# A change to a kernel

A Trainium2 kernel in Tile. Each change is traced through the code before it is run; then its result is given, and at the end why.

## The inputs

From the reference program:

~~~python
D_MODEL = 1024
BATCH = 1
SEQ = 512
DEPTH = 2
D_MIX = D_MODEL
D_SGU = D_MIX // 2
SGU_GROUPS = 4
SGU_GROUP_DIM = D_SGU // SGU_GROUPS
CHUNK = 128
D_ATTN = D_MIX - D_SGU
N_HEADS = 4
HEAD_DIM = D_ATTN // N_HEADS // 2
V_HEAD_DIM = 2 * HEAD_DIM
ROT_DIM = HEAD_DIM // 4
ROPE_THETA = 500000.0
Q_BLOCK = 128
D_FF = 2816
CONV_WIDTH = 3
EPS = 1e-6
D_IN = 2 * D_SGU + 3 * D_ATTN
kernel_name = "hybrid_sgu_diffattn_convffn"
_first_inputs = setup_inputs
_narrow_inputs = setup_inputs
~~~

The reference program's inputs, by name, type and shape:

~~~text
x: float32 [1, 512, 1024]
positions: int32 [1, 512]
attn_norm: float32 [2, 1024]
w_in: float32 [2, 1024, 2560]
sgu_v_norm: float32 [2, 512]
sgu_w_spatial: float32 [2, 4, 128, 128]
sgu_b_spatial: float32 [2, 4, 128]
lambda_q1: float32 [2, 64]
lambda_k1: float32 [2, 64]
lambda_q2: float32 [2, 64]
lambda_k2: float32 [2, 64]
subln_gain: float32 [2, 128]
w_out: float32 [2, 1024, 1024]
ffn_norm: float32 [2, 1024]
w_up: float32 [2, 1024, 5632]
conv_w: float32 [2, 3, 5632]
conv_b: float32 [2, 5632]
w_down: float32 [2, 2816, 1024]
final_norm: float32 [1024]
~~~

## The kernel

This version passes the check below. Parts that the changes do not touch are left out, as marked.

~~~python
import math
from collections import deque
from contextlib import ExitStack
from functools import partial
import numpy as np
import concourse.bass as bass
import concourse.tile as tile
from concourse import mybir
from concourse._compat import with_exitstack
from concourse.masks import make_identity
F32 = mybir.dt.float32
F32R = mybir.dt.float32r
BF16 = mybir.dt.bfloat16
I32 = mybir.dt.int32
AF = mybir.ActivationFunctionType
ALU = mybir.AluOpType
PSUM = bass.MemoryType.PSUM
P = 128
S = 512
D = 1024
KD = D // P
NT = S // P
DEPTH = 2
D_SGU = 512
NG = 4
NH = 4
HD = 64
ROT = 16
HALF = ROT // 2
D_FF = 2816
NF = D_FF // P
EPS = 1e-6
THETA = 500000.0
FF_SPLIT = (12, 10)
HEAD_LATE = 6
MIX_AT = (9, 10, 12, 13)
NEG = -1e30
C_AN = 0
C_FN = C_AN + DEPTH * KD
C_LN = C_FN + DEPTH * KD
C_CW = C_LN + KD
C_CB = C_CW + DEPTH * 2 * NF * 3
C_SL = C_CB + DEPTH * 2 * NF
C_VN = C_SL + DEPTH
N_PAR = C_VN + DEPTH * NG
def _pieces():
    out, rest = [], 2.0 * math.pi
    for _ in range(4):
        e = math.floor(math.log2(rest))
        q = 2.0 ** (e - 11)
        c = math.floor(rest / q) * q
        out.append(c)
        rest -= c
    return out
TWO_PI = _pieces()
MAGIC = 1.5 * 2.0**23
@with_exitstack
def trunk(ctx: ExitStack, tc, a, out):
    nc = tc.nc
    pool = lambda name, bufs, **kw: ctx.enter_context(tc.tile_pool(name=name, bufs=bufs, **kw))
    cp = pool("cp", 1)
    wp = pool("wp", 3)
# ... lines 63 to 67 left out
    ps_mm = pool("ps_mm", 4, space=PSUM)
    ps_sc = pool("ps_sc", 2, space=PSUM)
    ps_tr = pool("ps_tr", 2, space=PSUM)
    def slot(name):
        return sp.tile([P, S], F32R, tag="s", name=name)
    def fslot(name):
        return sp.tile([P, S], F32, tag="s", name=name)
    def tmp(name, n=S):
        return tp.tile([P, 514], F32, tag="t", name=name)[:, :n]
    def mm_bank(name):
        return ps_mm.tile([P, S], F32, tag="mm", name=name)
    def tr_bank(name):
        return ps_tr.tile([P, S], F32, tag="tr", name=name)
    pinned = [False]
    last = {}
    order = mybir.DependencyInfo(mybir.DependencyClass.NoSync, mybir.DependencyReason.DATA)
    def pin(i):
        if pinned[0]:
            i = i.ins
            if i.engine in last:
                tc.add_manual_dep(i, last[i.engine], order, reason="order")
            last[i.engine] = i.name
    class Ordered:
        def __init__(self, engine):
            self.engine = engine
        def __getattr__(self, op):
            return lambda *args, **kw: pin(getattr(self.engine, op)(*args, **kw))
    pe, act, dve, gps = Ordered(nc.tensor), Ordered(nc.scalar), Ordered(nc.vector), Ordered(nc.gpsimd)
    mm, transpose = pe.matmul, pe.transpose
    hT = [cp.tile([P, S], F32, tag=f"hT{m}", name=f"hT{m}") for m in range(KD)]
    par = cp.tile([P, N_PAR], F32, name="par")
    nc.scalar.dma_start(out=par[:, :C_CW], in_=a["par"][:, :C_CW])
    warm = cp.tile([P, 1], F32, name="warm")
    dve.memset(warm, 0.0)
    act.activation(warm, warm, AF.Sin)
    zeros = cp.tile([P, S], BF16, name="zeros")
    nc.vector.memset(zeros, 0.0)
    idle = mm_bank("idle")
    for i in range(9):
        mm(idle, zeros[:, :P], zeros, start=True, stop=True)
    specs = []
    for l in range(DEPTH):
        specs += [a["w_in"][l, c] for c in range(20)]
        specs += [a["w_out"][l, c] for c in range(8)]
        for half in range(2):
            lo = 0 if half == 0 else FF_SPLIT[0] // 2
            hi = lo + FF_SPLIT[half] // 2
            specs += [a["w_up"][l, c] for c in range(4 * lo, 4 * hi)]
            for c in range(4):
                w = a["w_dn%d" % half][l, c]
                specs += [w[:, k * 256 : min(k + 4, FF_SPLIT[half]) * 256] for k in range(0, FF_SPLIT[half], 4)]
    loaded = []
    AHEAD = 2
    def block(i):
        while len(loaded) <= min(i + AHEAD, len(specs) - 1):
            j = len(loaded)
            n = specs[j].shape[-1]
            if j >= len(specs) - 6:
                loaded.append(kept(j, n))
                continue
            raw = wp.tile([P, 1024], F32, tag="raw", name=f"raw{j}")[:, :n]
            h = wp.tile([P, 1024], F32R, tag="wh", name=f"wh{j}")[:, :n]
            lo = wp.tile([P, 1024], F32R, tag="wl", name=f"wl{j}")[:, :n]
            if j < KD // 4:
                for k in range(4):
                    m = 4 * j + k
                    c = slice(k * 256, (k + 1) * 256)
                    nc.sync.dma_start(out=hT[m], in_=a["xT"][m])
                    nc.sync.dma_start(out=raw[:, c], in_=specs[j][:, c])
                    if m < 2:
                        dve.tensor_copy(h[:, c], raw[:, c])
                    norm.scaled(m)
                    if m >= 2:
                        act.copy(h[:, c], raw[:, c])
                    dve.tensor_sub(lo[:, c], raw[:, c], h.bitcast(F32)[:, c])
                    if m < 4:
                        norm.squared(m, True)
            else:
                nc.sync.dma_start(out=raw, in_=specs[j])
                act.copy(h, raw)
                mixer = j % (len(specs) // DEPTH) < 28
                eng = gps if mixer and j > 1 or j % 3 == 1 else dve
                eng.tensor_sub(lo, raw, h.bitcast(F32))
            loaded.append((h, lo))
        return loaded[i]
    def kept(j, n):
        raw = wp.tile([P, 1024], F32, tag="raw", name=f"raw{j}")[:, :n]
        nc.sync.dma_start(out=raw, in_=specs[j])
        parts = []
        for o in range(0, n, S):
            h, lo = slot(f"wh{j}_{o}"), slot(f"wl{j}_{o}")
            r = raw[:, o : o + S]
            act.copy(h, r)
            (gps if (o // S + j) % 2 else dve).tensor_sub(lo, r, h.bitcast(F32))
            parts += [(h[:, c : c + 256], lo[:, c : c + 256]) for c in (0, 256)]
        return parts
    nxt = [0]
    def next_block():
        nxt[0] += 1
        return block(nxt[0] - 1)
    def feat_step(banks, x, w, col, first, last):
        (xh, xl), (h, lo) = x, w
        for j, b in enumerate(banks):
            c = slice(col + j * P, col + j * P + P)
            mm(b, h[:, c], xh, start=first, stop=False)
            mm(b, h[:, c], xl, start=False, stop=False)
            mm(b, lo[:, c], xh, start=False, stop=last)
    def feat_gemm(banks, xs):
        for k, x in enumerate(xs):
            if k % 4 == 0:
                w = next_block()
            feat_step(banks, x, w, k % 4 * 256, k == 0, k == len(xs) - 1)
            yield
    def tok_gemm(banks, xs):
        for k, (xh, xl) in enumerate(xs):
            if k % 4 == 0:
                h, lo = next_block()
            c = slice(k % 4 * 256, (k % 4 + 1) * 256)
            last = k == len(xs) - 1
            for t in range(NT):
                ts = slice(t * P, (t + 1) * P)
                o = banks[t // 2][:, t % 2 * 256 : t % 2 * 256 + 256]
                mm(o, xh[:, ts], h[:, c], start=k == 0 and t % 2 == 0, stop=False)
                mm(o, xh[:, ts], lo[:, c], start=False, stop=False)
                mm(o, xl[:, ts], h[:, c], start=False, stop=last and t % 2 == 1)
            yield
    def run(steps, n=None):
        for i, _ in enumerate(steps):
            if due:
                due.popleft()()
            if i + 1 == n:
                break
    due = deque()
    def nothing():
        pass
    def flush():
        while due:
            due.popleft()()
    ident = cp.tile([P, P], F32, name="ident")
    make_identity(nc, ident)
    mask = cp.tile([P, S], F32, name="mask")
    gps.memset(mask, 0.0)
    gps.affine_select(
        out=mask[:, S - P :], in_=mask[:, S - P :], compare_op=ALU.is_ge, fill=NEG,
        base=0, pattern=[[-1, P]], channel_multiplier=1,
    )
    CT = cp.tile([P, S], F32, name="CT")
    ST = cp.tile([P, S], F32, name="ST")
    wides = []
    def rotary_tables():
        W = NT * HALF
        posf = sm.tile([P, NT], F32, tag="posf", name="posf", bufs=1)
        v = nc.vector
        v.tensor_copy(posf, posi)
        T = lambda n: sm.tile([P, W], F32, tag=n, name=n, bufs=1)
        r = T("rr")
        v.tensor_tensor(
            out=r.rearrange("p (t f) -> p t f", f=HALF),
            in0=posf.unsqueeze(2).to_broadcast([P, NT, HALF]),
            in1=invf.unsqueeze(1).to_broadcast([P, NT, HALF]),
            op=ALU.mult,
        )
        def turns(name, unit):
            k = T(name)
            v.tensor_scalar(k, r, 1.0 / (2.0 * math.pi) / unit, MAGIC, op0=ALU.mult, op1=ALU.add)
            v.tensor_scalar(k, k, MAGIC, unit, op0=ALU.subtract, op1=ALU.mult)
            return k
        def less(k, c):
            v.scalar_tensor_tensor(r, k, -TWO_PI[c], r, op0=ALU.mult, op1=ALU.add)
        k1 = turns("k1", 2.0**24)
        less(k1, 0)
        less(k1, 1)
        k2 = turns("k2", 2.0**12)
        less(k2, 0)
        less(k1, 2)
        less(k2, 1)
        k3 = turns("k3", 1.0)
        less(k3, 0)
        less(k3, 1)
        less(k2, 2)
        less(k3, 2)
        less(k1, 3)
        less(k2, 3)
        k4 = turns("k4", 1.0)
        less(k4, 0)
        less(k4, 1)
        less(k4, 2)
        v.tensor_scalar(r, r, math.pi, -math.pi, op0=ALU.min, op1=ALU.max)
        cs = T("cs")
        v.tensor_scalar(cs, r, -1.0, None, op0=ALU.mult)
        v.tensor_tensor(out=cs, in0=cs, in1=r, op=ALU.max)
        v.tensor_scalar(cs, cs, -1.0, math.pi / 2, op0=ALU.mult, op1=ALU.add)
        sn = T("sn")
        nc.scalar.activation(sn, r, AF.Sin)
        nc.scalar.activation(cs, cs, AF.Sin)
        for nm, src, dst, fill in (("c", cs, CT, 1.0), ("s", sn, ST, 0.0)):
            wide = tp.tile([P, 514], F32, tag="t", name=f"wide{nm}")[:, :S]
            nc.gpsimd.memset(wide, fill)
            w5 = wide.rearrange("p (t c x f) -> p t c x f", t=NT, c=2, f=HALF)
            s3 = src.rearrange("p (t f) -> p t f", f=HALF)
            for c in range(2):
                if nm == "c":
                    v.tensor_copy(w5[:, :, c, 0, :], s3)
                else:
                    v.tensor_scalar(w5[:, :, c, 0, :], s3, -1.0, None, op0=ALU.mult)
                v.tensor_copy(w5[:, :, c, 1, :], s3)
            wides.append((nm, wide, dst))
    def rotary_turn():
        for nm, wide, dst in wides:
            bank = tr_bank(f"rot{nm}")
            for t in range(NT):
                transpose(bank[:, t * P : (t + 1) * P], wide[:, t * P : (t + 1) * P], ident)
            dve.tensor_copy(dst, bank)
    SHUF = [(i + HALF if i < HALF else i - HALF if i < ROT else i) for i in range(32)]
    def rsqrt(x, n, name):
        y = sm.tile([P, n], F32, tag=f"rs{n}", name=name, bufs=4)
        t = sm.tile([P, n], F32, tag=f"rt{n}", name=f"{name}t", bufs=2)
        v = nc.vector
        v.tensor_scalar(y.bitcast(I32), x.bitcast(I32), -0.5, 1597463007.0, op0=ALU.mult, op1=ALU.add)
        v.tensor_scalar(x, x, -0.5, None, op0=ALU.mult)
        for _ in range(3):
            v.tensor_mul(t, x, y)
            v.tensor_mul(t, t, y)
            v.scalar_tensor_tensor(y, t, 1.5, y, op0=ALU.add, op1=ALU.mult)
        return y
    class Norm:
        def __init__(self, tag, gcol):
            self.tag, self.gcol = tag, gcol
            self.acc = lp.tile([P, S], F32, tag="acc", name=f"acc_{tag}", bufs=1)
            self.parts = []
        def feed(self, m):
            self.scaled(m)
            self.squared(m)
        def scaled(self, m):
            g = par[:, self.gcol + m : self.gcol + m + 1]
            h = slot(f"gh{m}_{self.tag}")
            lo = slot(f"gl{m}_{self.tag}")
            act.activation(h, hT[m], AF.Identity, scale=g)
            dve.scalar_tensor_tensor(lo, hT[m], g, h.bitcast(F32), op0=ALU.mult, op1=ALU.subtract)
            self.parts.append((h, lo))
        def squared(self, m, on_pool=False):
            sq = self.acc if m == 0 else tmp(f"sq{m}_{self.tag}")
            if on_pool:
                gps.tensor_mul(sq, hT[m], hT[m])
            else:
                act.activation(sq, hT[m], AF.Square)
            if m > 0:
                (dve if m == KD - 1 or m > 4 and self.tag == "a0" else gps).tensor_add(self.acc, self.acc, sq)
        def sums(self):
            bank = tr_bank(f"ss_{self.tag}")
            for t in range(NT):
                transpose(bank[:, t * P : (t + 1) * P], self.acc[:, t * P : (t + 1) * P], ident)
            ss = sm.tile([P, NT], F32, tag="ss", name=f"ss_{self.tag}", bufs=2)
            dve.reduce_sum(ss, bank.rearrange("p (t d) -> p t d", t=NT), axis=mybir.AxisListType.X)
            nc.vector.tensor_scalar(ss, ss, 1.0 / D, EPS, op0=ALU.mult, op1=ALU.add)
            self.rcol = rsqrt(ss, NT, f"rcol_{self.tag}")
        def rows(self):
            rb = tr_bank(f"sr_{self.tag}")
            for t in range(NT):
                transpose(
                    rb[:, t * P : (t + 1) * P], self.rcol[:, t : t + 1].to_broadcast([P, P]), ident
                )
            self.rstd = lp.tile([P, S], F32, tag="rstd", name=f"rstd_{self.tag}")
            nc.scalar.copy(self.rstd, rb)
    def split(name, src, eng=None):
        h, lo = slot(f"{name}h"), slot(f"{name}l")
        act.copy(h, src)
        (eng or dve).tensor_sub(lo, src, h.bitcast(F32))
        return h, lo
    posi = sm.tile([P, NT], I32, tag="posi", name="posi", bufs=1)
    nc.scalar.dma_start(out=posi, in_=a["pos"])
    invf = sm.tile([P, HALF], F32, tag="invf", name="invf", bufs=1)
    nc.scalar.dma_start(out=invf, in_=a["invf"].partition_broadcast(P))
    norm = Norm("a0", C_AN)
    pinned[0] = True
    block(0)
    for m in range(4, KD):
        norm.squared(m)
    rotary_tables()
    nc.sync.dma_start(out=par[:, C_CW:], in_=a["par"][:, C_CW:])
    for l in range(DEPTH):
        lam_init = 0.8 - 0.6 * float(np.exp(-0.3 * l))
        xs = norm.parts
        lamv = tmp(f"lamv{l}", 4 * HD).rearrange("p (v d) -> p v d", d=HD)
        nc.sync.dma_start(out=lamv, in_=a["lam"][l].rearrange("(v d) -> v d", d=HD).partition_broadcast(P))
        bsb = lp.tile([P, NG, P], F32, tag="bsb", name=f"bsb{l}")
        nc.sync.dma_start(out=bsb, in_=a["b_s"][l].partition_broadcast(P))
        wsp = tmp(f"wsp{l}").rearrange("p (g q) -> p g q", g=NG)
        nc.sync.dma_start(out=wsp, in_=a["w_sT"][l])
        def small():
            lpr = sm.tile([P, 2, HD], F32, tag="lpr", name=f"lpr{l}", bufs=1)
            dve.tensor_mul(lpr, lamv[:, 0::2, :], lamv[:, 1::2, :])
            lsum = sm.tile([P, 2], F32, tag="lsum", name=f"lsum{l}", bufs=1)
            dve.reduce_sum(lsum, lpr, axis=mybir.AxisListType.X)
            act.activation(lsum, lsum, AF.Exp)
            nlam = sm.tile([P, 1], F32, tag="nlam", name=f"nlam{l}", bufs=2)
            dve.tensor_sub(nlam, lsum[:, 1:2], lsum[:, 0:1])
            dve.tensor_scalar(nlam, nlam, -lam_init, None, op0=ALU.add)
            sgain = sm.tile([P, 1], F32, tag="sgain", name=f"sgain{l}", bufs=2)
            dve.tensor_scalar(sgain, par[:, C_SL + l : C_SL + l + 1], 1.0 - lam_init, None, op0=ALU.mult)
            return nlam, sgain
        ws_h = lp.tile([P, NG, P], F32R, tag="wsh", name=f"wsh{l}")
        ws_l = lp.tile([P, NG, P], F32R, tag="wsl", name=f"wsl{l}")
        def spatial():
            gps.affine_select(
                out=wsp, in_=wsp, compare_op=ALU.is_ge, fill=0.0, base=0,
                pattern=[[0, NG], [1, P]], channel_multiplier=-1,
            )
            act.copy(ws_h, wsp)
            gps.tensor_sub(ws_l, wsp, ws_h.bitcast(F32))
        qs, ks = [None] * NH, [None] * NH
        va = [lp.tile([P, NH, 2, P], F32R, tag=f"va{t}", name=f"va{t}_{l}") for t in range(NT)]
        scale = HD**-0.5
        def rope(banks, store, at, name):
            t1, sh = [None, None], [None, None]
            def turn(j):
                sh[j] = tmp(f"{name}{l}_{at + j}sh")
                dve.stream_shuffle(sh[j], banks[j], SHUF)
                t1[j] = tmp(f"{name}{l}_{at + j}t1")
                dve.tensor_mul(t1[j], banks[j], Cr)
                gps.tensor_mul(sh[j], sh[j], Sr)
                gps.tensor_add(t1[j], t1[j], sh[j])
            def part(j):
                store[at + j] = split(f"{name}{l}_{at + j}", t1[j])
            due.extend([partial(turn, 0), partial(turn, 1), partial(part, 0), partial(part, 1)])
        def queries(hp):
            banks = [mm_bank(f"q{2 * hp + j}_{l}") for j in range(2)]
            yield from feat_gemm(banks, xs)
            rope(banks, qs, 2 * hp, "q")
        def keys(hp):
            banks = [mm_bank(f"k{2 * hp + j}_{l}") for j in range(2)]
            yield from feat_gemm(banks, xs)
            rope(banks, ks, 2 * hp, "k")
        def values(hp):
            banks = [mm_bank(f"va{b}_{hp}_{l}") for b in range(2)]
            yield from tok_gemm(banks, xs)
            def view(t):
                src = banks[t // 2][:, t % 2 * 256 : t % 2 * 256 + 256].rearrange("p (h d) -> p h d", h=2)
                return src, va[t][:, 2 * hp : 2 * hp + 2], norm.rcol[:, t : t + 1]
            def high(t):
                src, dst, r = view(t)
                act.activation(dst[:, :, 0], src, AF.Identity, scale=r)
            def low(t):
                src, dst, r = view(t)
                dve.scalar_tensor_tensor(
                    dst[:, :, 1], src, r, dst.bitcast(F32)[:, :, 0], op0=ALU.mult, op1=ALU.subtract
                )
            due.extend([
                lambda: (high(0), high(1)), lambda: (low(0), low(1), high(2), high(3)), lambda: (low(2), low(3)),
            ])
        vg, us, ya, ys = [None] * 2, [None] * NG, [None] * NH, [None] * NG
        def gate_values(gp):
            banks = [mm_bank(f"vs{b}_{gp}_{l}") for b in range(2)]
            yield from tok_gemm(banks, xs)
            gs = sm.tile([P, 8], F32, tag="gs", name=f"gs{l}_{gp}", bufs=2)
            vts, sqs = [None] * 2, [None] * 2
            r = []
            def gelu(b):
                vts[b] = tmp(f"vs{l}_{gp}_{b}")
                for x in range(2):
                    c = slice(x * 256, x * 256 + 256)
                    t = 2 * b + x
                    act.activation(vts[b][:, c], banks[b][:, c], AF.Gelu_apprx_tanh, scale=norm.rcol[:, t : t + 1])
            def square(b):
                sqs[b] = tmp(f"vq{l}_{gp}_{b}")
                act.activation(sqs[b], vts[b], AF.Square)
            def sums():
                for b in range(2):
                    dve.reduce_sum(
                        gs[:, 4 * b : 4 * b + 4], sqs[b].rearrange("p (x d) -> p x d", d=P), axis=mybir.AxisListType.X
                    )
                nc.vector.tensor_scalar(gs, gs, 1.0 / P, EPS, op0=ALU.mult, op1=ALU.add)
                r.append(rsqrt(gs, 8, f"gr{l}_{gp}"))
            def normed(b):
                v3 = vts[b].rearrange("p (x d) -> p x d", d=P)
                rb = r[0][:, 4 * b : 4 * b + 4].unsqueeze(2).to_broadcast([P, 4, P])
                dve.tensor_tensor(out=v3, in0=v3, in1=rb, op=ALU.mult)
            def parts():
                vg[gp] = [split(f"vg{l}_{gp}_{b}", vts[b]) for b in range(2)]
            due.extend([
                partial(gelu, 0), partial(gelu, 1), lambda: (square(0), square(1)), sums, nothing, nothing,
                lambda: (normed(0), normed(1)), parts,
            ])
        def gates(c):
            banks = [mm_bank(f"u{2 * c + j}_{l}") for j in range(2)]
            yield from feat_gemm(banks, xs)
            def one(j):
                us[2 * c + j] = fslot(f"u{2 * c + j}_{l}")
                dve.tensor_mul(us[2 * c + j], banks[j], norm.rstd)
            due.extend([partial(one, 0), partial(one, 1)])
        def gelu(g):
            act.activation(us[g], us[g], AF.Gelu_apprx_tanh)
# ... lines 460 to 469 left out
            def biased():
                ys[g] = fslot(f"y{l}_{g}")
                dve.scalar_tensor_tensor(
                    ys[g].rearrange("p (c q) -> p c q", c=NT),
                    bm.rearrange("p (c q) -> p c q", c=NT),
                    par[:, C_VN + l * NG + g : C_VN + l * NG + g + 1],
                    bsb[:, g, :].unsqueeze(1).to_broadcast([P, NT, P]),
                    op0=ALU.mult, op1=ALU.add,
                )
            return biased
        def gated(g):
            dve.tensor_mul(ys[g], ys[g], us[g])
            ys[g] = split(f"ys{l}_{g}", ys[g])
        class Head:
            def __init__(self, h):
                self.o = tmp(f"o{l}_{h}")
                self.esum = sm.tile([P, 2, NT], F32, tag="esum", name=f"esum{l}_{h}")
                self.ssq = sm.tile([P, NT], F32, tag="ssq", name=f"ssq{l}_{h}")
        class Unit:
            def __init__(self, h, qt, head):
                self.h, self.qt, self.n, self.head = h, qt, (qt + 1) * P, head
                self.name = f"{l}_{h}_{qt}"
            def scores(self):
                (qh, ql), (kh, kl) = qs[self.h], ks[self.h]
                n = self.n
                qsl = slice(n - P, n)
                bk = [ps_sc.tile([P, S], F32, tag="sc", name=f"sc{self.name}_{c}") for c in range(2)]
                for x, y, st, en in ((qh, kh, True, False), (qh, kl, False, False), (ql, kh, False, True)):
                    for c in range(2):
                        rows = slice(c * HD, (c + 1) * HD)
                        mm(bk[c][:, :n], x[rows, qsl], y[rows, :n], start=st, stop=en)
                self.mn = sm.tile([P, 2], F32, tag="mn", name=f"mn{self.name}")
                self.p = [tmp(f"s{self.name}_{c}") for c in range(2)]
                for c in range(2):
                    dve.tensor_tensor_reduce(
                        out=self.p[c][:, :n], in0=bk[c][:, :n], in1=mask[:, S - n :], op0=ALU.add, op1=ALU.min,
                        scale=-scale, scalar=3e38, accum_out=self.mn[:, c : c + 1],
                    )
            def exps(self):
                n, qt = self.n, self.qt
                for c in range(2):
                    p = self.p[c][:, :n]
                    act.activation(
                        p, p, AF.Exp, bias=self.mn[:, c : c + 1], scale=-1.0,
                        accum_out=self.head.esum[:, c, qt : qt + 1],
                    )
            def difference(self):
                n, qt = self.n, self.qt
                e0, e1 = [self.head.esum[:, c, qt : qt + 1] for c in range(2)]
                p0, p1 = [self.p[c][:, :n] for c in range(2)]
                cf = sm.tile([P, 2], F32, tag="cf", name=f"cf{self.name}")
                nc.vector.reciprocal(cf[:, 0:1], e1)
                nc.vector.scalar_tensor_tensor(cf[:, 1:2], e0, cf[:, 0:1], nlam, op0=ALU.mult, op1=ALU.mult)
                dve.scalar_tensor_tensor(p0, p1, cf[:, 1:2], p0, op0=ALU.mult, op1=ALU.add)
            def turn(self):
                self.bt = tr_bank(f"at{self.name}")
                for kt in range(self.qt + 1):
                    ksl = slice(kt * P, (kt + 1) * P)
                    transpose(self.bt[:, ksl], self.p[0][:, ksl], ident)
            def high(self):
                n = self.n
                self.a = [ap_.tile([P, S], F32R, tag=f"aT{x}", name=f"aT{x}{self.name}") for x in "hl"]
                act.copy(self.a[0][:, :n], self.bt[:, :n])
            def low(self):
                n = self.n
                ah, al = self.a
                dve.tensor_sub(al[:, :n], self.bt[:, :n], ah.bitcast(F32)[:, :n])
            def values(self):
                ah, al = self.a
                qt = self.qt
                self.bo = tr_bank(f"av{self.name}")
                for kt in range(qt + 1):
                    ksl = slice(kt * P, (kt + 1) * P)
                    v = va[kt][:, self.h]
                    mm(self.bo[:, : 2 * P], ah[:, ksl], v.rearrange("p x d -> p (x d)"), start=kt == 0, stop=False)
                    mm(self.bo[:, :P], al[:, ksl], v[:, 0], start=False, stop=kt == qt)
                self.o = self.head.o[:, qt * P : (qt + 1) * P]
            def out(self):
                dve.reduce_sum(self.o, self.bo[:, : 2 * P].rearrange("p (x d) -> p d x", x=2), axis=mybir.AxisListType.X)
            def out_square(self):
                sq = sm.tile([P, P], F32, tag="osq", name=f"osq{self.name}", bufs=2)
                act.activation(sq, self.o, AF.Square, accum_out=self.head.ssq[:, self.qt : self.qt + 1])
            def out_rms(self):
                v, ssq = nc.vector, self.head.ssq
                r0 = sm.tile([P, NT], F32, tag="r0", name=f"r0{self.name}")
                v.reciprocal(r0, self.head.esum[:, 0])
                v.tensor_mul(ssq, ssq, r0)
                v.tensor_mul(ssq, ssq, r0)
                v.tensor_scalar(ssq, ssq, 1.0 / P, EPS, op0=ALU.mult, op1=ALU.add)
                self.r = rsqrt(ssq, NT, f"or{self.name}")
                v.tensor_mul(self.r, self.r, r0)
            def out_norm(self):
                o3 = self.head.o.rearrange("p (t d) -> p t d", t=NT)
                dve.tensor_tensor(out=o3, in0=o3, in1=self.r.unsqueeze(2).to_broadcast([P, NT, P]), op=ALU.mult)
            def out_turn(self):
                self.bt = (mm_bank if self.h < 2 else tr_bank)(f"ot{self.name}")
                for t in range(NT):
                    transpose(self.bt[:, t * P : (t + 1) * P], self.head.o[:, t * P : (t + 1) * P], ident)
            def out_high(self):
                yh, yl = ya[self.h] = slot(f"yah{self.name}"), slot(f"yal{self.name}")
                act.activation(yh, self.bt, AF.Identity, scale=sgain)
            def out_low(self):
                yh, yl = ya[self.h]
                dve.scalar_tensor_tensor(yl, self.bt, sgain, yh.bitcast(F32), op0=ALU.mult, op1=ALU.subtract)
        def products():
            yield from gate_values(0)
            yield from queries(0)
            yield from gate_values(1)
            yield from keys(0)
            yield from values(0)
            yield from queries(1)
            yield from keys(1)
            yield from values(1)
            yield from gates(0)
            yield from gates(1)
            yield from project()
        pairs = []
        def project():
            pairs.extend([mm_bank(f"wo{2 * c + j}_{l}") for j in range(2)] for c in range(2))
            for k0 in range(0, KD, 2):
                w = next_block()
                for c in range(2):
                    for k in (k0, k0 + 1):
                        x = [ya[0], ya[1], ya[2], ys[0], ys[1], ys[2], ys[3], ya[3]][k]
                        feat_step(pairs[c], x, w, (2 * c + k - k0) * 256, k == 0, k == KD - 1)
                        yield
        pinned[0] = True
        last.clear()
        steps = products()
        run(steps, 8)
        due.extend([nothing, nothing])
        run(steps, 2)
        norm.sums()
        run(steps, 3)
        norm.rows()
        run(steps, 2)
        if l == 0:
            rotary_turn()
        Cr, Sr = fslot(f"Cr{l}"), fslot(f"Sr{l}")
        dve.tensor_mul(Cr, CT, norm.rstd)
        dve.tensor_mul(Sr, ST, norm.rstd)
        run(steps, 13)
        spatial()
        run(steps, 12)
        nlam, sgain = small()
        todo = [(h, qt) for h in range(NH) for qt in range(NT)]
        units = []
        biased = []
        def at(i):
            return units[i] if 0 <= i < len(units) else None
        for i in range(len(todo) + 2):
            u0 = None
            u1, u2, u3 = at(i - 1), at(i - 2), at(i - 3)
            ot = at(i - HEAD_LATE)
            if ot and ot.qt < NT - 1:
                ot = None
            if ot:
                ot.out_turn()
# ... lines 628 to 667 left out
            if i < 8:
                run(steps, 1)
            if i == len(todo):
                gated(0)
                gelu(2)
                gelu(3)
        end = units[-1]
        end.out()
        run(steps, 1)
        gated(1)
        end.out_square()
        end.out_rms()
        run(steps, 2)
        gated(2)
        run(steps, 2)
        end.out_norm()
        gated(3)
        run(steps, 1)
        end.out_turn()
        end.out_high()
        end.out_low()
        run(steps)
        flush()
        mixed = [ya[0], ya[1], ya[2], ys[0], ys[1], ys[2], ys[3], ya[3]]
        norm = Norm(f"f{l}", C_FN + l * KD)
        def residual(c, banks):
            for j in range(2):
                m = 2 * c + j
                dve.tensor_add(hT[m], banks[j], hT[m])
                norm.feed(m)
        for c in range(2):
            residual(c, pairs[c])
        for c in range(2, 4):
            banks = [mm_bank(f"wo{2 * c + j}_{l}") for j in range(2)]
            run(feat_gemm(banks, mixed))
            residual(c, banks)
        pinned[0] = False
        xs = norm.parts
        def conv(bank, f, name):
            u = tmp(f"up_{name}", S + 2)
            gps.memset(u[:, 0:2], 0.0)
            dve.tensor_mul(u[:, 2:], bank, norm.rstd)
            w = lambda j: par[:, C_CW + (l * 2 * NF + f) * 3 + j :][:, 0:1]
            b = par[:, C_CB + l * 2 * NF + f :][:, 0:1]
            c = tmp(name)
            act.activation(c, u[:, 0:S], AF.Identity, scale=w(0), bias=b)
            for j in (1, 2):
                dve.scalar_tensor_tensor(c, u[:, j : j + S], w(j), c, op0=ALU.mult, op1=ALU.add)
            return c
        f0 = 0
        last_layer = l == DEPTH - 1
        for half in range(2):
            nf = FF_SPLIT[half]
# ... lines 721 to 757 left out
    H = S // 2
    gain = [par[:, C_LN + m : C_LN + m + 1] for m in range(KD)]
    acc = lp.tile([P, S], F32, tag="acc", name="acc_last")
    def squares(m, cs, n):
        x = hT[m][:, cs]
        sq = acc if m == 0 else tmp(f"sq{m}_{cs.start}", n)
        if n < S and m == KD - 1:
            dve.tensor_mul(sq, x, x)
        else:
            act.activation(sq, x, AF.Square)
        if m > 0:
            (dve if m > 5 else gps).tensor_add(acc[:, cs], acc[:, cs], sq)
        act.activation(x, x, AF.Identity, scale=gain[m])
    for m in range(4):
        squares(m, slice(0, S), S)
    def products(th, c, js, amid=None):
        cs = slice(th * H, th * H + H)
        bank = mm_bank(f"dl{th}_{c}_{js[0]}")
        outs = {j: bank[:, i * H : (i + 1) * H] for i, j in enumerate(js)}
        for k, (xh, xl) in enumerate(acts):
            if amid and k == 2:
                amid()
            xh, xl = xh[:, cs], xl[:, cs]
            last_k = k == len(acts) - 1
            for j in js:
                h, lo = [w[:, j * P : (j + 1) * P] for w in weights[c][k]]
                mm(outs[j], h, xh, start=k == 0 and j == js[0], stop=False)
                mm(outs[j], h, xl, start=False, stop=False)
                mm(outs[j], lo, xh, start=False, stop=last_k and j == js[-1])
        for j in js:
            m = 2 * c + j
            dve.tensor_add(hT[m][:, cs], outs[j], hT[m][:, cs])
            squares(m, cs, H)
    def columns(th):
        bank = tr_bank(f"ss_last{th}")
# ... lines 793 to 795 left out
        ss = sm.tile([P, 2], F32, tag="ss2", name=f"ss_last{th}", bufs=2)
        t = sm.tile([P, 2], F32, tag="st2", name=f"st_last{th}", bufs=2)
        r = sm.tile([P, 2], F32, tag="sr2", name=f"rcol_last{th}", bufs=2)
# ... lines 799 to 801 left out
        xm = sm.tile([P, 2], F32, tag="sm2", name=f"sm_last{th}", bufs=2)
# ... lines 803 to 808 left out
    def result(th, r):
        cs = slice(th * H, th * H + H)
        bank, other = tr_bank(f"sr_last{th}"), mm_bank(f"sc_last{th}")
# ... lines 812 to 814 left out
        rstd = lp.tile([P, H], F32, tag="rstd", name=f"rstd_last{th}")
# ... lines 816 to 837 left out
    result(1, columns(1))
def _block(w, c0, n, k0, nk):
    b = w[k0 * P : (k0 + nk) * P, c0 : c0 + n].reshape(nk, P, n)
    return b.transpose(1, 0, 2).reshape(P, nk * n)
def _feat(w, c0):
    return [_block(w, c0, 256, k, 4) for k in range(0, KD, 4)]
def _cols(v):
    return v.reshape(v.shape[0] // P, P, *v.shape[1:]).swapaxes(0, 1)
# ... lines 846 to 852 left out
        win.append([b for c in (o_v, o_q, o_v + 256, o_k, o_a, o_q + 256, o_k + 256, o_a + 256, 0, 256) for b in _feat(w, c)])
        wo = w_out[l].reshape(KD, P, D)[[4, 5, 6, 0, 1, 2, 3, 7]].reshape(D, D)
        part = lambda c, k, n: _block(wo, 256 * c, 256, k, n)
        both = lambda k: np.concatenate([part(0, k, 2), part(1, k, 2)], axis=1)
        wout.append([both(k) for k in (0, 2, 4, 6)] + [b for c in (2, 3) for b in _feat(wo, 256 * c)])
        wup.append([b for c in range(NF // 2) for o in (0, D_FF) for b in _feat(w_up[l], o + 256 * c)])
        wd0.append([_block(w_dn[l], 256 * c, 256, 0, n0) for c in range(4)])
        wd1.append([_block(w_dn[l], 256 * c, 256, n0, n1) for c in range(4)])
    par = np.concatenate(
        [_cols(i["attn_norm"][l]) for l in range(DEPTH)]
        + [_cols(i["ffn_norm"][l]) for l in range(DEPTH)]
        + [_cols(i["final_norm"])]
        + [_cols(np.ascontiguousarray(i["conv_w"][l].T)).reshape(P, -1) for l in range(DEPTH)]
        + [_cols(i["conv_b"][l]) for l in range(DEPTH)]
# ... lines 867 to 870 left out
    lam = np.stack([i["lambda_q1"], i["lambda_k1"], i["lambda_q2"], i["lambda_k2"]], axis=1)
# ... lines 872 to 883 left out
def kernel(**inputs):
# ... lines 885 to 888 left out
    for name, v in _layout({k: np.asarray(v) for k, v in inputs.items()}).items():
        v = np.ascontiguousarray(v)
        arrays[f"in_{name}"] = v
        aps[name] = nc.dram_tensor(f"in_{name}", v.shape, mybir.dt.from_np(v.dtype), kind="ExternalInput").ap()
    out = nc.dram_tensor("out_0", (KD, P, S), F32, kind="ExternalOutput").ap()
# ... lines 894 to 899 left out
~~~

## The check

Each version is built for the chip and then run in the instruction-level simulator with its race detector on. The run must end, and the outputs must be finite and agree with the reference within bounds. A version can fail by a data race, a semaphore race, a deadlock, NaN or inf, wrong values, a read of memory that it has not written, or a refusal by the build. The simulator fills memory that was never written with NaN and refuses most reads of bytes that still belong to an earlier tile. Tile gives a tile its slot at its first write; tiles of one tag take their slots in the order in which the code first writes them, while other ready work may be reordered; a deadlock over slots is found when the kernel is built.

## Change 1, to the kernel above

~~~diff
--- before.py
+++ after.py
@@ -76,6 +76,8 @@
         return tp.tile([P, 514], F32, tag="t", name=name)[:, :n]
     def mm_bank(name):
         return ps_mm.tile([P, S], F32, tag="mm", name=name)
+    def sc_bank(name):
+        return ps_sc.tile([P, S], F32, tag="sc", name=name)
     def tr_bank(name):
         return ps_tr.tile([P, S], F32, tag="tr", name=name)
     pinned = [False]
@@ -93,6 +95,7 @@
         def __getattr__(self, op):
             return lambda *args, **kw: pin(getattr(self.engine, op)(*args, **kw))
     pe, act, dve, gps = Ordered(nc.tensor), Ordered(nc.scalar), Ordered(nc.vector), Ordered(nc.gpsimd)
+    sync = Ordered(nc.sync)
     mm, transpose = pe.matmul, pe.transpose
     hT = [cp.tile([P, S], F32, tag=f"hT{m}", name=f"hT{m}") for m in range(KD)]
     par = cp.tile([P, N_PAR], F32, name="par")
@@ -118,8 +121,8 @@
                 specs += [w[:, k * 256 : min(k + 4, FF_SPLIT[half]) * 256] for k in range(0, FF_SPLIT[half], 4)]
     loaded = []
     AHEAD = 2
-    def block(i):
-        while len(loaded) <= min(i + AHEAD, len(specs) - 1):
+    def block(i, ahead=AHEAD):
+        while len(loaded) <= min(i + ahead, len(specs) - 1):
             j = len(loaded)
             n = specs[j].shape[-1]
             if j >= len(specs) - 6:
@@ -128,28 +131,43 @@
             raw = wp.tile([P, 1024], F32, tag="raw", name=f"raw{j}")[:, :n]
             h = wp.tile([P, 1024], F32R, tag="wh", name=f"wh{j}")[:, :n]
             lo = wp.tile([P, 1024], F32R, tag="wl", name=f"wl{j}")[:, :n]
-            if j < KD // 4:
-                for k in range(4):
-                    m = 4 * j + k
-                    c = slice(k * 256, (k + 1) * 256)
-                    nc.sync.dma_start(out=hT[m], in_=a["xT"][m])
-                    nc.sync.dma_start(out=raw[:, c], in_=specs[j][:, c])
-                    if m < 2:
-                        dve.tensor_copy(h[:, c], raw[:, c])
-                    norm.scaled(m)
-                    if m >= 2:
-                        act.copy(h[:, c], raw[:, c])
-                    dve.tensor_sub(lo[:, c], raw[:, c], h.bitcast(F32)[:, c])
-                    if m < 4:
-                        norm.squared(m, True)
-            else:
-                nc.sync.dma_start(out=raw, in_=specs[j])
-                act.copy(h, raw)
-                mixer = j % (len(specs) // DEPTH) < 28
-                eng = gps if mixer and j > 1 or j % 3 == 1 else dve
-                eng.tensor_sub(lo, raw, h.bitcast(F32))
+            (sync if j < 6 else nc.sync).dma_start(out=raw, in_=specs[j])
+            act.copy(h, raw)
+            mixer = j % (len(specs) // DEPTH) < 28
+            eng = gps if (j > 6 if mixer else j % 3 == 1) else dve
+            eng.tensor_sub(lo, raw, h.bitcast(F32))
             loaded.append((h, lo))
         return loaded[i]
+    def opening():
+        first = [[], []]
+        for m in range(KD):
+            sync.dma_start(out=hT[m], in_=a["xT"][m])
+            c = slice(m % 2 * 256, m % 2 * 256 + 256)
+            if m % 2 == 0:
+                tiles = [(fslot(f"or{b}_{m}"), slot(f"oh{b}_{m}"), slot(f"ol{b}_{m}")) for b in range(2)]
+            for b, (r, h, lo) in enumerate(tiles):
+                spec = specs[2 * b + m // 4]
+                sync.dma_start(out=r[:, c], in_=spec[:, m % 4 * 256 : (m % 4 + 1) * 256])
+                first[b].append((h[:, c], lo[:, c]))
+            if m == 0:
+                r, h, lo = tiles[0]
+                dve.tensor_copy(h[:, c], r[:, c])
+                dve.tensor_sub(lo[:, c], r[:, c], h.bitcast(F32)[:, c])
+            norm.scaled(m)
+            for b, (r, h, lo) in enumerate(tiles):
+                if m > 0 or b > 0:
+                    act.copy(h[:, c], r[:, c])
+                    dve.tensor_sub(lo[:, c], r[:, c], h.bitcast(F32)[:, c])
+            norm.squared(m)
+            if m > 0:
+                for _ in range(2):
+                    next(rotary)
+            if m == 5:
+                loaded.extend([None] * 4)
+                block(4, 0)
+        block(5, 0)
+        nxt[0] = 4
+        return first
     def kept(j, n):
         raw = wp.tile([P, 1024], F32, tag="raw", name=f"raw{j}")[:, :n]
         nc.sync.dma_start(out=raw, in_=specs[j])
@@ -178,18 +196,20 @@
                 w = next_block()
             feat_step(banks, x, w, k % 4 * 256, k == 0, k == len(xs) - 1)
             yield
+    def tok_step(banks, x, w, first, last):
+        (xh, xl), (h, lo) = x, w
+        for t in range(NT):
+            ts = slice(t * P, (t + 1) * P)
+            o = banks[t // 2][:, t % 2 * 256 : t % 2 * 256 + 256]
+            mm(o, xh[:, ts], h, start=first and t % 2 == 0, stop=False)
+            mm(o, xh[:, ts], lo, start=False, stop=False)
+            mm(o, xl[:, ts], h, start=False, stop=last and t % 2 == 1)
     def tok_gemm(banks, xs):
-        for k, (xh, xl) in enumerate(xs):
+        for k, x in enumerate(xs):
             if k % 4 == 0:
                 h, lo = next_block()
             c = slice(k % 4 * 256, (k % 4 + 1) * 256)
-            last = k == len(xs) - 1
-            for t in range(NT):
-                ts = slice(t * P, (t + 1) * P)
-                o = banks[t // 2][:, t % 2 * 256 : t % 2 * 256 + 256]
-                mm(o, xh[:, ts], h[:, c], start=k == 0 and t % 2 == 0, stop=False)
-                mm(o, xh[:, ts], lo[:, c], start=False, stop=False)
-                mm(o, xl[:, ts], h[:, c], start=False, stop=last and t % 2 == 1)
+            tok_step(banks, x, (h[:, c], lo[:, c]), k == 0, k == len(xs) - 1)
             yield
     def run(steps, n=None):
         for i, _ in enumerate(steps):
@@ -217,8 +237,9 @@
     def rotary_tables():
         W = NT * HALF
         posf = sm.tile([P, NT], F32, tag="posf", name="posf", bufs=1)
-        v = nc.vector
+        v = dve
         v.tensor_copy(posf, posi)
+        yield
         T = lambda n: sm.tile([P, W], F32, tag=n, name=n, bufs=1)
         r = T("rr")
         v.tensor_tensor(
@@ -227,42 +248,46 @@
             in1=invf.unsqueeze(1).to_broadcast([P, NT, HALF]),
             op=ALU.mult,
         )
+        yield
         def turns(name, unit):
             k = T(name)
             v.tensor_scalar(k, r, 1.0 / (2.0 * math.pi) / unit, MAGIC, op0=ALU.mult, op1=ALU.add)
+            yield
             v.tensor_scalar(k, k, MAGIC, unit, op0=ALU.subtract, op1=ALU.mult)
+            yield
             return k
         def less(k, c):
             v.scalar_tensor_tensor(r, k, -TWO_PI[c], r, op0=ALU.mult, op1=ALU.add)
-        k1 = turns("k1", 2.0**24)
-        less(k1, 0)
-        less(k1, 1)
-        k2 = turns("k2", 2.0**12)
-        less(k2, 0)
-        less(k1, 2)
-        less(k2, 1)
-        k3 = turns("k3", 1.0)
-        less(k3, 0)
-        less(k3, 1)
-        less(k2, 2)
-        less(k3, 2)
-        less(k1, 3)
-        less(k2, 3)
-        k4 = turns("k4", 1.0)
-        less(k4, 0)
-        less(k4, 1)
-        less(k4, 2)
+            yield
+        k1 = yield from turns("k1", 2.0**24)
+        yield from less(k1, 0)
+        yield from less(k1, 1)
+        k2 = yield from turns("k2", 2.0**12)
+        yield from less(k2, 0)
+        yield from less(k1, 2)
+        yield from less(k2, 1)
+        k3 = yield from turns("k3", 1.0)
+        yield from less(k3, 0)
+        yield from less(k3, 1)
+        yield from less(k2, 2)
+        yield from less(k3, 2)
+        yield from less(k1, 3)
+        yield from less(k2, 3)
+        k4 = yield from turns("k4", 1.0)
+        yield from less(k4, 0)
+        yield from less(k4, 1)
+        yield from less(k4, 2)
         v.tensor_scalar(r, r, math.pi, -math.pi, op0=ALU.min, op1=ALU.max)
         cs = T("cs")
         v.tensor_scalar(cs, r, -1.0, None, op0=ALU.mult)
         v.tensor_tensor(out=cs, in0=cs, in1=r, op=ALU.max)
         v.tensor_scalar(cs, cs, -1.0, math.pi / 2, op0=ALU.mult, op1=ALU.add)
         sn = T("sn")
-        nc.scalar.activation(sn, r, AF.Sin)
-        nc.scalar.activation(cs, cs, AF.Sin)
+        act.activation(sn, r, AF.Sin)
+        act.activation(cs, cs, AF.Sin)
         for nm, src, dst, fill in (("c", cs, CT, 1.0), ("s", sn, ST, 0.0)):
             wide = tp.tile([P, 514], F32, tag="t", name=f"wide{nm}")[:, :S]
-            nc.gpsimd.memset(wide, fill)
+            gps.memset(wide, fill)
             w5 = wide.rearrange("p (t c x f) -> p t c x f", t=NT, c=2, f=HALF)
             s3 = src.rearrange("p (t f) -> p t f", f=HALF)
             for c in range(2):
@@ -305,14 +330,11 @@
             act.activation(h, hT[m], AF.Identity, scale=g)
             dve.scalar_tensor_tensor(lo, hT[m], g, h.bitcast(F32), op0=ALU.mult, op1=ALU.subtract)
             self.parts.append((h, lo))
-        def squared(self, m, on_pool=False):
+        def squared(self, m):
             sq = self.acc if m == 0 else tmp(f"sq{m}_{self.tag}")
-            if on_pool:
-                gps.tensor_mul(sq, hT[m], hT[m])
-            else:
-                act.activation(sq, hT[m], AF.Square)
+            act.activation(sq, hT[m], AF.Square)
             if m > 0:
-                (dve if m == KD - 1 or m > 4 and self.tag == "a0" else gps).tensor_add(self.acc, self.acc, sq)
+                (dve if m == KD - 1 or self.tag == "a0" else gps).tensor_add(self.acc, self.acc, sq)
         def sums(self):
             bank = tr_bank(f"ss_{self.tag}")
             for t in range(NT):
@@ -340,20 +362,18 @@
     nc.scalar.dma_start(out=invf, in_=a["invf"].partition_broadcast(P))
     norm = Norm("a0", C_AN)
     pinned[0] = True
-    block(0)
-    for m in range(4, KD):
-        norm.squared(m)
-    rotary_tables()
-    nc.sync.dma_start(out=par[:, C_CW:], in_=a["par"][:, C_CW:])
+    rotary = rotary_tables()
+    first = opening()
+    sync.dma_start(out=par[:, C_CW:], in_=a["par"][:, C_CW:])
     for l in range(DEPTH):
         lam_init = 0.8 - 0.6 * float(np.exp(-0.3 * l))
         xs = norm.parts
         lamv = tmp(f"lamv{l}", 4 * HD).rearrange("p (v d) -> p v d", d=HD)
-        nc.sync.dma_start(out=lamv, in_=a["lam"][l].rearrange("(v d) -> v d", d=HD).partition_broadcast(P))
+        sync.dma_start(out=lamv, in_=a["lam"][l].rearrange("(v d) -> v d", d=HD).partition_broadcast(P))
         bsb = lp.tile([P, NG, P], F32, tag="bsb", name=f"bsb{l}")
-        nc.sync.dma_start(out=bsb, in_=a["b_s"][l].partition_broadcast(P))
+        sync.dma_start(out=bsb, in_=a["b_s"][l].partition_broadcast(P))
         wsp = tmp(f"wsp{l}").rearrange("p (g q) -> p g q", g=NG)
-        nc.sync.dma_start(out=wsp, in_=a["w_sT"][l])
+        sync.dma_start(out=wsp, in_=a["w_sT"][l])
         def small():
             lpr = sm.tile([P, 2, HD], F32, tag="lpr", name=f"lpr{l}", bufs=1)
             dve.tensor_mul(lpr, lamv[:, 0::2, :], lamv[:, 1::2, :])
@@ -390,8 +410,10 @@
             def part(j):
                 store[at + j] = split(f"{name}{l}_{at + j}", t1[j])
             due.extend([partial(turn, 0), partial(turn, 1), partial(part, 0), partial(part, 1)])
+        def query_banks(hp):
+            return [mm_bank(f"q{2 * hp + j}_{l}") for j in range(2)]
         def queries(hp):
-            banks = [mm_bank(f"q{2 * hp + j}_{l}") for j in range(2)]
+            banks = query_banks(hp)
             yield from feat_gemm(banks, xs)
             rope(banks, qs, 2 * hp, "q")
         def keys(hp):
@@ -416,9 +438,8 @@
                 lambda: (high(0), high(1)), lambda: (low(0), low(1), high(2), high(3)), lambda: (low(2), low(3)),
             ])
         vg, us, ya, ys = [None] * 2, [None] * NG, [None] * NH, [None] * NG
-        def gate_values(gp):
-            banks = [mm_bank(f"vs{b}_{gp}_{l}") for b in range(2)]
-            yield from tok_gemm(banks, xs)
+        def gate_values(gp, banks, steps):
+            yield from steps
             gs = sm.tile([P, 8], F32, tag="gs", name=f"gs{l}_{gp}", bufs=2)
             vts, sqs = [None] * 2, [None] * 2
             r = []
@@ -493,7 +514,7 @@
                 (qh, ql), (kh, kl) = qs[self.h], ks[self.h]
                 n = self.n
                 qsl = slice(n - P, n)
-                bk = [ps_sc.tile([P, S], F32, tag="sc", name=f"sc{self.name}_{c}") for c in range(2)]
+                bk = [sc_bank(f"sc{self.name}_{c}") for c in range(2)]
                 for x, y, st, en in ((qh, kh, True, False), (qh, kl, False, False), (ql, kh, False, True)):
                     for c in range(2):
                         rows = slice(c * HD, (c + 1) * HD)
@@ -571,10 +592,28 @@
             def out_low(self):
                 yh, yl = ya[self.h]
                 dve.scalar_tensor_tensor(yl, self.bt, sgain, yh.bitcast(F32), op0=ALU.mult, op1=ALU.subtract)
+        def value_banks(gp, bank=mm_bank):
+            return [bank(f"vs{b}_{gp}_{l}") for b in range(2)]
+        def both_first():
+            vb, qb = value_banks(0), query_banks(0)
+            def steps():
+                for k, x in enumerate(xs):
+                    tok_step(vb, x, first[0][k], k == 0, k == KD - 1)
+                    yield
+                    feat_step(qb, x, first[1][k], 0, k == 0, k == KD - 1)
+                    yield
+            yield from gate_values(0, vb, steps())
+            rope(qb, qs, 0, "q")
         def products():
-            yield from gate_values(0)
-            yield from queries(0)
-            yield from gate_values(1)
+            if l == 0:
+                yield from both_first()
+                banks = value_banks(1, sc_bank)
+            else:
+                banks = value_banks(0)
+                yield from gate_values(0, banks, tok_gemm(banks, xs))
+                yield from queries(0)
+                banks = value_banks(1)
+            yield from gate_values(1, banks, tok_gemm(banks, xs))
             yield from keys(0)
             yield from values(0)
             yield from queries(1)
@@ -583,34 +622,48 @@
             yield from gates(0)
             yield from gates(1)
             yield from project()
-        pairs = []
+        pairs, final = [], []
         def project():
             pairs.extend([mm_bank(f"wo{2 * c + j}_{l}") for j in range(2)] for c in range(2))
-            for k0 in range(0, KD, 2):
+            for k0 in range(0, KD - 2, 2):
                 w = next_block()
                 for c in range(2):
                     for k in (k0, k0 + 1):
-                        x = [ya[0], ya[1], ya[2], ys[0], ys[1], ys[2], ys[3], ya[3]][k]
-                        feat_step(pairs[c], x, w, (2 * c + k - k0) * 256, k == 0, k == KD - 1)
+                        x = [ya[0], ya[1], ya[2], ys[0], ys[1], ys[2]][k]
+                        feat_step(pairs[c], x, w, (2 * c + k - k0) * 256, k == 0, False)
                         yield
+            final.append(next_block())
+        def project_last(k):
+            for c in range(2):
+                feat_step(pairs[c], mixed[k], final[0], (2 * c + k - KD + 2) * 256, False, k == KD - 1)
         pinned[0] = True
         last.clear()
         steps = products()
-        run(steps, 8)
-        due.extend([nothing, nothing])
-        run(steps, 2)
-        norm.sums()
-        run(steps, 3)
-        norm.rows()
-        run(steps, 2)
         if l == 0:
+            run(steps, 16)
+            due.extend([nothing] * 4)
+            norm.sums()
+            for _ in rotary:
+                pass
+            run(steps, 4)
+            norm.rows()
+            run(steps, 2)
             rotary_turn()
+        else:
+            run(steps, 8)
+            due.extend([nothing, nothing])
+            run(steps, 2)
+            norm.sums()
+            run(steps, 3)
+            norm.rows()
+            run(steps, 2)
         Cr, Sr = fslot(f"Cr{l}"), fslot(f"Sr{l}")
         dve.tensor_mul(Cr, CT, norm.rstd)
         dve.tensor_mul(Sr, ST, norm.rstd)
-        run(steps, 13)
+        run(steps, 28 - (22 if l == 0 else 15))
         spatial()
         run(steps, 12)
+        flush()
         nlam, sgain = small()
         todo = [(h, qt) for h in range(NH) for qt in range(NT)]
         units = []
@@ -682,13 +735,19 @@
         run(steps, 2)
         end.out_norm()
         gated(3)
-        run(steps, 1)
+        run(steps)
+        mixed = [ya[0], ya[1], ya[2], ys[0], ys[1], ys[2], ys[3], None]
+        late = [sc_bank(f"wo{4 + j}_{l}") for j in range(2)]
+        more = feat_gemm(late, mixed)
+        run(more, 6)
         end.out_turn()
         end.out_high()
         end.out_low()
-        run(steps)
+        mixed[-1] = ya[3]
+        project_last(KD - 2)
+        run(more, 1)
+        project_last(KD - 1)
         flush()
-        mixed = [ya[0], ya[1], ya[2], ys[0], ys[1], ys[2], ys[3], ya[3]]
         norm = Norm(f"f{l}", C_FN + l * KD)
         def residual(c, banks):
             for j in range(2):
@@ -697,10 +756,11 @@
                 norm.feed(m)
         for c in range(2):
             residual(c, pairs[c])
-        for c in range(2, 4):
-            banks = [mm_bank(f"wo{2 * c + j}_{l}") for j in range(2)]
-            run(feat_gemm(banks, mixed))
-            residual(c, banks)
+        run(more)
+        residual(2, late)
+        banks = [mm_bank(f"wo{6 + j}_{l}") for j in range(2)]
+        run(feat_gemm(banks, mixed))
+        residual(3, banks)
         pinned[0] = False
         xs = norm.parts
         def conv(bank, f, name):
~~~

### Trace

1. The hunks, in order.
- `sc_bank` names tag `sc` of `ps_sc`; `sync = Ordered(nc.sync)` pins DMAs on that queue.
- `block` takes `ahead`; its opening branch goes, and the low part moves to `gps` for mixer `j > 6`.
- `opening()` is new: 24 tiles of tag `s`, `hT`, specs 0–3, then blocks 4 and 5 (tags `raw`, `wh`, `wl`).
- `tok_step` is split out of `tok_gemm`.
- `rotary_tables` becomes a pinned generator.
- `squared` loses its Pool form.
- `both_first` interleaves gate values 0 and queries 0; in layer 0, gate values 1 use `sc` banks.
- `project` yields 12 steps, keeps its fourth block in `final`, and `project_last` uses it later.
- The step schedule and a `flush()` change.
- The tail starts `more = feat_gemm(late, mixed)` on `sc` banks before `end.out_turn()`.

2. Opening indices. For m=0, `spec = specs[2 * b + m // 4]` gives specs 0 and 2, columns 0:256. For m=3 they are specs 0 and 2, columns 768:1024, written into half 256:512 of the tile made at m=2. For m=7 they are specs 1 and 3. The layout order `o_v, o_q, o_v + 256` makes specs 0–1 gate values, 2–3 queries and 4–5 the second gate values. At m=0, b=0 is split on VectorE and b=1 by the loop guard `m > 0 or b > 0`, so every half is written before it is read. `nxt[0] = 4` agrees with four `None` entries and blocks 4 and 5.

3. Does the rotary generator run out early? Its yields are 2, plus 8 from `turns`, plus 14 from `less`, making 24. The opening takes 7×2 = 14, so no `next` raises `StopIteration`. The rest, with both Sin calls and the wide tiles, runs in `for _ in rotary` before `rotary_turn()`. The writes to `wides` therefore precede its reads.

4. Slots of tag `s`: the opening first-writes 24 + 16 = 40 tiles. The pool's count is in the left-out lines. Counted without any being freed, the older schedule's 16 normed parts, 8 query, 8 key, 8 `vg` slots and 2 `us` by the time `gates(1)` reads `xs` come to 42. Raw tiles are also freed by their splits, so the opening needs no 41st slot.

5. Layer 0 due queue. `run(steps, 16)` covers `both_first`. The four `nothing` entries are popped at steps 17–20. `norm.sums()` is emitted before them, so `rcol` exists for `gelu` at 21 and 22. `Cr` and `Sr` follow step 22, and the query `turn(0)` pops at 29. Key banks first appear at step 25, after both `gelu` reads of the `vs` banks; value banks at 33, after the query turns at 29–30. Gate 1's two `sc` banks are read at 33–34, before any scores. Steps total 16+4+2+6+12 = 40, and layer 1 has 15+13+12 = 40. `flush()` at 40 emits the key turns before queries 1 reuse those banks.

6. PSUM accumulation in `both_first`: `vb` and `qb` are four separate banks, so a `first_mm` in one cannot clear bits of another; the Trainium skill's PSUM page limits that clearing to the bank holding the output and the quadrants written. Within a `vb` bank only `t % 2 == 0` starts, and the second column half finds clear bits. That closes.

7. `project`: indices 0–11 use `ya[0..2]` and `ys[0..2]`, the same as before. `run(steps)` after `gated(3)` runs them out and then executes `final.append(next_block())`. The column `(2 * c + k - KD + 2) * 256` equals the old `(2 * c + k - k0) * 256` with k0=6. Values agree.

8. Does the tail have enough weight slots, now that `final` stays open? `wp = pool("wp", 3)`, so tag `wh` has three slots. Call the final block F; in layer 0 it is 20+3 = 23. `block(F)` loads ahead through F+2 = 25. The slots of `wh` are then for 23, 24 and 25, once 22's matmuls end.

9. `run(more, 6)` runs k=0..5.
- At k=0, `next_block()` returns 24 and loads 26. Block 26's first write to `wh` is `act.copy(h, raw)`. Block 23 is still to be read by `project_last`. Block 24 is freed after k=3, which needs no `ya[3]`, so 26 may take 24's slot if any free slot serves.
- At k=4, `next_block()` returns 25 and loads 27, emitting another `act.copy(h, raw)`. The three slots hold 23, 25 and 26.

10. Who can free one for 27?
- 23 is read until `project_last(KD - 1)`, which uses `mixed[7] = ya[3]`.
- 25 is read by k=4..7 of `more`, whose k=7 also uses `mixed[7]`.
- 26 is read only by the later gemm for `residual(3, banks)`, whose PE instructions are pinned after those.

All three wait on `ya[3]`, directly or through PE order.

11. Who writes `ya[3]`? `end.out_high()` does: `act.activation(yh, self.bt, ...)`, emitted after `run(more, 6)`. Is ScalarE order fixed there? `pinned[0]` becomes False only after all residuals, and `act` is `Ordered`, so `pin` adds an edge from every ScalarE instruction to the previous one. `out_high` therefore follows block 27's `act.copy`.

12. Could another slot or path open? Indices 26 and 27 lie below `len(specs) - 6` in layer 0, so the `kept` path with tag `s` is not used. `AHEAD` is 2 in this call, since `next_block` passes no `ahead`. The prefetch happens inside k=4, before its yield, so stopping at six steps does not avoid it. If slots were reused strictly in turn, block 26 would already wait on 23, which is the same cycle one block earlier.

13. The older order escapes this: its fourth block's last matmuls came in `run(steps)` after `out_low()`, and the block two past the next was requested only later, after `out_high` was queued on ScalarE.

14. Remaining places: `late` takes the two `sc` banks after the last scores are read. `mixed[-1] = ya[3]` changes the same list `more` iterates, and k=6 resumes before k=7. These close.

15. Weighing: the indices, bank order and values hold. The decisive fault is the cycle `act.copy` of block 27 → a `wh` slot → matmuls on `ya[3]` → `out_high` → ScalarE order behind that `act.copy`. It does not depend on timing and arises in layer 0. The forecast is a deadlock over slots, expected to be found when the kernel is built.

Verdict before the run: it deadlocks (chance of passing: 4 in 100).

### Result

The version deadlocked.

~~~text
DeadlockException: Deadlock detected!
Tile wh27_2263 (needed by I-2266, InstTensorCopy from kernel.py::96) is waiting for a slot of tag 'wh' of pool 'wp' (bufs=3); all of that tag's slots are held by wh23_2128, wh25_2225, wh26_2233.
Tile raw30_2454 (needed by I-2457, InstDMACopy from kernel.py::134) is waiting for a slot of tag 'raw' of pool 'wp' (bufs=3); all of that tag's slots are held by raw27_2262, raw28_2374, raw29_2404.
If the tiles on a line above must be live at the same time, raise bufs= for their tag or give some of them another tag.
  line 954, in kernel: with tile.TileContext(nc) as tc:
~~~

## Trying a fix

Steps 8 to 12 found this fault: the wait of wh27_2263 on wh23_2128, wh25_2225 and wh26_2233 is theirs. It comes from k=4 of `run(more, 6)`. Requesting one block ahead in `more` postpones block 27 and keeps all six early steps.

~~~diff
--- before.py
+++ after.py
@@ -181,7 +181,7 @@
         return parts
     nxt = [0]
-    def next_block():
+    def next_block(ahead=AHEAD):
         nxt[0] += 1
-        return block(nxt[0] - 1)
+        return block(nxt[0] - 1, ahead)
     def feat_step(banks, x, w, col, first, last):
         (xh, xl), (h, lo) = x, w
@@ -191,8 +191,8 @@
             mm(b, h[:, c], xl, start=False, stop=False)
             mm(b, lo[:, c], xh, start=False, stop=last)
-    def feat_gemm(banks, xs):
+    def feat_gemm(banks, xs, ahead=AHEAD):
         for k, x in enumerate(xs):
             if k % 4 == 0:
-                w = next_block()
+                w = next_block(ahead)
             feat_step(banks, x, w, k % 4 * 256, k == 0, k == len(xs) - 1)
             yield
@@ -739,5 +739,5 @@
         mixed = [ya[0], ya[1], ya[2], ys[0], ys[1], ys[2], ys[3], None]
         late = [sc_bank(f"wo{4 + j}_{l}") for j in range(2)]
-        more = feat_gemm(late, mixed)
+        more = feat_gemm(late, mixed, 1)
         run(more, 6)
         end.out_turn()
~~~

At k=0, `block(24, 1)` loads nothing new; at k=4, `block(25, 1)` loads 26 into 24's slot. Blocks 27 and 28 are requested by the gemm before `residual(3, banks)`, after `out_high` and the matmuls that free 23 and 25. At most three blocks are live, and layer 1 repeats this count. The remaining risk is a fault that the build error hid, in the left-out lines or in values or races; the indices and PSUM banks recount cleanly. Chance of passing: 86 in 100.

The patched version passed the check.

The run confirms that the patched version builds and passes the check; it was not run on a chip. The patch cures the fault for the check. It keeps `run(more, 6)` and the late `project_last`. What it gives up is one block of prefetch in `more`: block 26 is requested at k=4 instead of k=0, and block 27 only in the last gemm. The printed lines show no other place that needs mending.

## Why change 1 failed

The rule that decides the case is slots against pinned order: a prefetch whose copy stands ahead of the producer on ScalarE must not need a slot that only that producer can free. It comes from `wp = pool("wp", 3)` and from `pin` in the code; the message confirms the holders.

Before the change, the fourth `w_out` block was used up in `run(steps)` after `out_low()`, so `out_high` was already queued when block 27 was requested.

On a chip. The build stops while the instructions are being ordered, so no program exists and nothing reaches a chip.

On a chip. The build stops while the instructions are being ordered, so no program exists and nothing reaches a chip.

The trace in hindsight. Steps 8 to 11 decided it: the trace named block 27 as the waiter and 23, 25 and 26 as the holders before the run. Recounts of the 24 rotary yields, 40 opening tiles, 40 steps per layer and block 23 agree with the code.

Step 1 has one move the wrong way round: mixer blocks above 6 already had their low part on `gps`, and in `block` it is blocks 4 to 6 that move to VectorE. Step 11 is false in one phrase, "from every ScalarE instruction": only calls through `act` are pinned, and `nc.scalar.copy(self.rstd, rb)` is not. Both ends of the cycle use `act`, so the finding stands.

Step 4 rests on a left-out pool size, and how many of its 42 are held at once rests on the left-out lines of the unit loop; the printed lines give neither. The result settles step 12's doubt over strict slot rotation: tile 26 obtained a slot and the stop came at 27. The pass of the patched version shows that no second fault within the check's reach was hidden behind the cycle.

To carry over. When a change holds a weight block open across later work, list which blocks own each slot at every prefetch and who must run before one is freed. Then check whether the prefetch's own pinned copy sits ahead of that producer on the same engine.
